# A change to a kernel

A Trainium2 kernel in raw Bass. Each change is traced through the code before it is run; then its result is given, and at the end why.

## The inputs

From the reference program:

~~~python
D_MODEL = 1024
BATCH = 1
SEQ = 256
DEPTH = 2
HEAD_DIM = 64
N_HEADS_A = D_MODEL // (2 * HEAD_DIM)
N_HEADS_B = D_MODEL // (2 * HEAD_DIM)
N_HEADS_C = D_MODEL // (2 * HEAD_DIM)
A_WIDTH = N_HEADS_A * HEAD_DIM
B_WIDTH = N_HEADS_B * HEAD_DIM
HYB_IN = 3 * A_WIDTH + 3 * B_WIDTH + N_HEADS_B
DIFF_QK = 2 * N_HEADS_C * HEAD_DIM
DIFF_V = N_HEADS_C * 2 * HEAD_DIM
D_FF = 2816
CONV_WIDTH = 3
ROPE_THETA = 10000.0
DILATED_PATTERNS = ((128, 1), (512, 4), (2048, 16))
BLOCK_Q = 128
NORM_EPS = 1e-6
SUBLN_EPS = 1e-5
N_EVEN = (DEPTH + 1) // 2
N_ODD = DEPTH // 2
CHUNK = 64
Q_BLOCK = 128
EPS = 1e-6
A_HEADS = 8
A_NOPE = 64
A_ROPE = 32
A_VDIM = 64
A_QLORA = 256
A_KVLORA = 128
B_HEADS = 4
B_DIM = 64
POOL_WINDOWS = (2, 4, 8, 16)
POOL_CH = 64
A_WIDTH_2 = A_HEADS * A_VDIM
B_WIDTH_2 = B_HEADS * B_DIM
C_WIDTH = len(POOL_WINDOWS) * POOL_CH
D_MIX = A_WIDTH_2 + B_WIDTH_2 + C_WIDTH
A_IN = A_QLORA + A_KVLORA + A_ROPE
B_IN = 3 * B_WIDTH_2
D_IN = A_IN + B_IN + C_WIDTH
def setup_inputs(seed=0):
    out = dict(first_inputs(seed))
    for name, value in second_inputs(seed + 1).items():
        if name != "x":
            out[name + "_2"] = value
    return out
def setup_inputs(seed=0):
    import zlib
    import numpy as np
    out = dict(_drawn_inputs(seed))
    spreads = {}
    factors = {'q_norm_g_2': 5.3,
     'kv_norm_g_2': 3.049,
     'final_g_2': 21.821,
     'pool_scale_2': 2.824,
     'b_group_2': 15.222}
    for name, (base, spread) in spreads.items():
        noise = np.random.default_rng([zlib.crc32(name.encode()), seed]).standard_normal(out[name].shape)
        drawn = base * np.exp(spread * noise) if base else spread * noise
        out[name] = __import__('jax').numpy.asarray(drawn.astype(out[name].dtype))
    for name, factor in factors.items():
        out[name] = (out[name] * factor).astype(out[name].dtype)
    return out
~~~

## The kernel

This version passes the check below. Parts that the changes do not touch are left out, as marked.

~~~python
import math
import numpy as np
import concourse.bass as bass
from concourse import mybir
from contextlib import ExitStack
F32 = mybir.dt.float32
F32R = mybir.dt.float32r
ALU = mybir.AluOpType
ACT = mybir.ActivationFunctionType
AX = mybir.AxisListType
P = 128
S = 256
NT = S // P
D = 1024
KT = D // P
HD = 64
# ... lines 17 to 21 left out
EG = NE // NG
DE = 256
LAYERS = 2
CH = 2048
RING = 3
AHEAD = 2
# ... lines 28 to 46 left out
WIDTH = {C_FB: KT * 8}
# ... lines 48 to 54 left out
LANES = NE // 2
# ... lines 56 to 81 left out
SMALL, SMALL_N = _columns([
    ("attn_g", 2 * KT), ("ffn_g", 2 * KT), ("norm1_g", 2 * KT), ("norm2_g", 2 * KT), ("c_g", 2 * 3),
    ("subln", 1), ("conv_b", 2 * FT), ("conv_w", 2 * 3 * FT), ("b_f", 1), ("router_b", 2),
    ("pool_scale", 2 * 256), ("lam", 4 * HD), ("pool_w", 2 * 4 * HD)])
CONST, CONST_N = _columns([
# ... lines 87 to 103 left out
def build(nc, x, stream, router, small, const, fgain, out):
    es = ExitStack()
    with es:
        def sb(name, shape, dt=F32):
            return es.enter_context(nc.sbuf_tensor(name, shape, dt))
        def sem(name):
            return es.enter_context(nc.semaphore(name))
        ring_at = -(-nc.sbuf_base // 32) * 32
        raw = sb("raw", [P, RING, CH])
        wh = sb("w_high", [P, RING, CH], F32R)
        wl = sb("w_low", [P, RING, CH], F32R)
        h = sb("residual", [P, NT, D])
        tok_at = -(-nc.sbuf_base // 32) * 32
        tok = sb("tok", [P, NT, D])
        xh_at = -(-nc.sbuf_base // 32) * 32
        xh = sb("x_high", [P, KT, S], F32R)
        xl = sb("x_low", [P, KT, S], F32R)
        ch_at = -(-nc.sbuf_base // 32) * 32
        ch = sb("c_high", [P, 3, S], F32R)
        cl = sb("c_low", [P, 3, S], F32R)
        qT = sb("qT", [P, 8, S])
        kT = sb("kT", [P, 8, S])
        sT_at = -(-nc.sbuf_base // 32) * 32
        sT = sb("stick_qkT", [P, 4, S])
        v_at = -(-nc.sbuf_base // 32) * 32
        v = sb("v", [P, NT, D])
        qk_tok_at = -(-nc.sbuf_base // 32) * 32
        qk_tok = sb("qk_tok", [P, NT, 512])
# ... lines 132 to 134 left out
        rope_b = sb("rope_b", [P, NT, 512])
# ... lines 136 to 139 left out
        den = sb("den", [P, 16, NT])
        rden = sb("rden", [P, 16, NT])
        sm_at = -(-nc.sbuf_base // 32) * 32
        sm = sb("scores_masked", [P, 2, 384])
        probs_at = -(-nc.sbuf_base // 32) * 32
        probs = sb("probs", [P, 4, 384])
        pr, prT = probs[:, 0:2, :], probs[:, 2:4, :]
# ... lines 147 to 153 stand in the diff
        gl = sb("hid_low", [P, 2, 2, S], F32R)
        sml = sb("small_sb", [P, SMALL_N])
        con = sb("const_sb", [P, CONST_N])
        fg_at = -(-nc.sbuf_base // 32) * 32
        fg = sb("final_gain", [P, D])
        ssq = sb("ssq", [P, NT, 2])
        rstd = sb("rstd", [P, NT])
# ... lines 161 to 173 left out
        spare_q = qk_tok[:, :, :].rearrange("p t d -> p (t d)")
        rw = spare_q[:, 0:384].rearrange("p (j n) -> p j n", j=24)
        rbig = spare_q[:, 512:512 + NT * NE].rearrange("p (t n) -> p t n", t=NT)
        rl = spare_q[:, 384:384 + NT * (NG + NE)].rearrange("p (t n) -> p t n", t=NT)
        rT = spare_q[0:NG + NE, 640:640 + S]
        lanes, share = spare_q[:, 576:576 + NT * LANES], spare_q[:, 960:960 + NT * NE]
        comb = sb("combine", [P, NPAIR])
        def over(name, shape, dt, at):
            return nc.alloc_sbuf_tensor_at(name, shape, dt, offset=at)
        half_at = [[(ring_at if i < 9 else ch_at - 9 * 4 * CH) + (2 * i + half) * 2 * CH for half in range(2)] for i in range(12)]
# ... lines 184 to 189 stand in the diff
        kept = over("routing_kept", [P, NT * (LANES + NE)], F32, c_tok_at + 4 * (2 * P + NT * (P + 2 * NE)))
        pos, share_over = kept[:, 0:NT * LANES], kept[:, NT * LANES:]
        xg = [over(f"slots_x{i}", [P, KT, 4 * CAP], F32, xh_at + i * 4 * KT * 4 * CAP) for i in range(2)]
        pick = over("pick", [P, 2, NT, 4 * CAP], F32R, probs_at)
        spread = over("spread", [P, 3, NT, P], F32R, sm_at)
        ys_high = over("result_high", [P, D], F32R, rope_b_at)
        ys_low = over("result_low", [P, D], F32R, probs_at + 2 * CH)
        hidT = over("hid_turned", [P, 2, P], F32, c_tok_at)
        turner = over("turner", [P, NT, P + 2 * NE], F32R, c_tok_at + 4 * 2 * P)
        m_gate = over("expert_gate", [P, DE], F32, sT_at + 8 * DE)
        m_hidden = over("expert_hid", [P, DE], F32, sT_at + 12 * DE)
        router_raw = rope_a[:, 1, P:P + KT * (NG + NE)]
        router_wh, router_wl = (sb(f"router_{n}", [P, KT * (NG + NE)], F32R) for n in ("high", "low"))
# ... lines 203 to 205 left out
        B = [es.enter_context(nc.psum_tensor(f"bank{i}", [P, 512], F32)) for i in range(8)]
        x_in = [sem(f"x_in{t}") for t in range(NT)]
        head_in, const_in, small_in, fg_in, out_done = map(sem, (
            "const_head_in", "const_in", "small_in", "fg_in", "out_done"))
        half_in = [[sem(f"chunk_in{i}_{part}") for part in range(2)] for i in range(RING)]
        w_high, w_low, chunk_used = map(sem, ("w_high_ready", "w_low_ready", "chunk_used"))
        ssq_ready, rstd_ready, tok_ready = map(sem, ("ssq_ready", "rstd_ready", "tok_ready"))
        pool_step = sem("pool_step")
        t_done, t_high, t_low = map(sem, ("t_done", "t_high_ready", "t_low_ready"))
        h_ready, bank_done = sem("h_ready"), sem("bank_done")
        dve_step, act_step = sem("dve_step"), sem("act_step")
        qk_tok_ready, qk_tr, qkT_ready, v_ready = map(sem, ("qk_tok_ready", "qk_transposed", "qkT_ready", "v_ready"))
        rows_done, fmask_ready = sem("forget_rows_done"), sem("forget_mask_ready")
        f_z, f_neg, f_ln, negc_ready = map(sem, ("forget_z_ready", "forget_neg_ready", "forget_ln_ready", "neg_c_ready"))
# ... lines 220 to 225 stand in the diff
            "expert_silu_ready", "expert_hid_ready", "expert_hid_transposed", "expert_hid_turned"))
        zero_ready = sem("zero_ready")
        slot_in = [[sem(f"expert_part_in{i}_{half}") for half in range(2)] for i in range(SLOTS)]
        part_used = sem("expert_part_used")
        lanes_ready, place_done, pick_ready, turner_ready, spread_done, spread_ready, comb_ready, route_ready = map(sem, (
            "lanes_ready", "places_done", "pick_ready", "turner_ready", "spread_done", "spread_ready", "combine_ready",
            "route_ready"))
        tok_high_ready, tok_low_ready, gx_done, x_even, x_odd = map(sem, (
            "tok_high_ready", "tok_low_ready", "slots_gathered", "slots_even_ready", "slots_odd_ready"))
        ys_half_done, ys_high_ready, ys_ready, sc_done = map(sem, (
            "result_half_done", "result_high_ready", "result_ready", "scatter_done"))
        over_turn = [sem(f"overflow_turn{l}") for l in range(LAYERS)]
        over_in = [sem(f"overflow_chunk_in{l}") for l in range(LAYERS)]
        c_ssq_ready, c_rstd_ready, c_tok_ready, mla_group, mla_q_copied = map(sem, (
            "c_ssq_ready", "c_rstd_ready", "c_tok_ready", "mla_group_done", "mla_q_copied"))
        z_done, na_ready, nexp_ready, ln_ready, sp_ready, cum_done, d_ready, a_ready, spv_done = map(sem, (
            "stick_z_done", "stick_na_ready", "stick_exp_ready", "stick_ln_ready", "stick_sp_ready", "stick_cum_done",
            "stick_d_ready", "stick_a_ready", "stick_pv_done"))
        pool_d, pool_dT, pool_y = map(sem, ("pool_d_done", "pool_dT_ready", "pool_y_done"))
        router_in, router_high, router_low = map(sem, ("router_in", "router_high_ready", "router_low_ready"))
        r_products = sem("router_products_done")
        r_biased, r_done, r_sub, r_exp, r_dif, r_exp2 = map(sem, (
            "router_biased", "router_done", "router_sub_ready", "router_exp_ready", "router_dif_ready", "router_exp2_ready"))
        block = es.enter_context(nc.Block())
        def cs(name, a=0, b=None):
            lo, hi = CONST[name]
            return con[:, lo + a:hi if b is None else lo + b]
        def ps(name, a=0, b=None):
            lo, hi = SMALL[name]
            return sml[:, lo + a:hi if b is None else lo + b]
        ident = cs("ident")
        @block.sync
        def _(sync):
# ... lines 259 to 265 left out
            for c in range(1, RING):
# ... lines 267 to 271 left out
            def load(c):
                u = c % RING
                n = WIDTH.get(c, CH) // 2
                if S_LAYER[1] <= c < S_LAYER[1] + RING:
                    sync.wait_ge(part_used, last_part(u) + 1)
                for part in range(2):
                    cols = slice(part * n, part * n + n)
                    sync.wait_ge(w_low, 2 * c - 2 * RING + part + 1)
                    sync.dma_start(raw[:, u, cols], stream[split_source(c)][:, cols]).then_inc(half_in[u][part], 16)
            def load_part(l, i):
# ... lines 282 to 290 left out
                elif at >= 3 * RING:
                    sync.wait_ge(s_done, 32 + 8 * (l + 1))
                else:
                    final = S_LAYER[l] + C_MOE - 1
                    final -= (final - at) % RING
                    if at < RING:
                        sync.wait_ge(w_low, 2 * final + 2)
                    else:
                        sync.wait_ge(chunk_used, final + 1)
                for half in range(2):
                    c, lo = part_source(l, i, half)
                    sync.dma_start(slot[at][half][:, :], stream[c][:, lo:lo + CH // 2]).then_inc(slot_in[at][half], 16)
            sync.wait_ge(w_low, 2)
            for c in range(RING, S_LAYER[1]):
# ... lines 305 to 312 left out
        def _(pool):
# ... lines 314 to 339 left out
            for l in range(LAYERS):
# ... lines 341 to 346 left out
                link(nc.gpsimd.tensor_scalar(msq[:, 4:8], msq[:, 0:4], 1.0, EPS, ALU.mult, ALU.add))
# ... lines 348 to 357 left out
        def _(act):
# ... lines 359 to 364 left out
            def split(c, off=0):
                u = c % RING
                if S_LAYER[1] <= c < S_LAYER[1] + RING:
                    act.wait_ge(part_used, last_part(RING + u) + 1)
                if c >= RING or not isinstance(off, int):
                    act.wait_ge(chunk_used, off * RING + (c - RING + 1))
                n = WIDTH.get(c, CH) // 2
                for half in range(2):
                    cols = slice(half * n, half * n + n)
                    act.wait_ge(half_in[u][half], (off + c // RING) * 16 + 16)
                    nc.scalar.activation(wh[:, u, cols], raw[:, u, cols], ACT.Copy).then_inc(w_high, 1)
# ... lines 376 to 384 left out
            def high(q, dst, gain, free):
                act.wait_ge(chunk_used, free) if free else None
# ... lines 387 to 400 left out
            def copy_v(c, banks, at, src=None):
                act.wait_ge(chunk_used, c + 1)
                for t in range(NT):
                    nc.scalar.activation(v[:, t, at:at + 512], B[banks + t][:, :], ACT.Copy).then_inc(v_ready, 1)
            def softmaxes(first, heads, between=None):
                for a in heads:
# ... lines 407 to 409 left out
                    for t, lo, hi in ((0, 0, 128), (1, 128, 384)):
                        ins = nc.scalar.activation(pr[:, a % 2, lo:hi], sm[:, a % 2, lo:hi], ACT.Exp,
                                                   bias=nmax[:, a, t:t + 1], scale=-1.0,
# ... lines 413 to 416 left out
            def head_squares(a):
                if a % 2 and a >= 3:
                    j = (a - 3) // 2
                    act.wait_ge(o_done, 16 + 2 * j + 2)
                    for t in range(NT):
                        ins = nc.scalar.activation((rope_a, rope_b)[j // 4][:, t, (j % 4) * P:(j % 4 + 1) * P],
# ... lines 423 to 425 left out
            def projections(c0, qk_first, first):
                for g in range(6):
                    c = c0 + 2 * g
                    split(c + AHEAD)
# ... lines 430 to 434 left out
                    split(c + 1 + AHEAD)
                    if g >= 4:
                        copy_v(c + 1, 2 * (g % 2), 512 * (g - 4))
            def plain(c0, n):
                for c in range(c0, c0 + n):
                    split(c + AHEAD)
# ... lines 441 to 453 stand in the diff
                    act.wait_ge(conv_ready, fi * 2 + 2)
                    nc.scalar.activation(gate[:, u, :], conv[:, u, :], ACT.Silu).then_inc(silu_ready, 1)
                def high_part(fi, u, buf, free):
                    act.wait_ge(hid_ready, fi + 1)
                    if free is not None:
                        act.wait_ge(chunk_used, free)
# ... lines 460 to 468 stand in the diff
                        c = c0 + 2 + 3 * j
                        for u in range(2):
                            fi = i * 4 + (f0 + 2 + 2 * j + u)
# ... lines 472 to 478 stand in the diff
            def moe(l):
                p0, q0 = l * NPAIR, l * NQUAD
                def slots_even(g, j, bank):
                    act.wait_ge(gx_done, 4 * (l * NG + g) + j + 1)
                    for kk in range(2):
                        k = 2 * j + kk
                        ins = nc.scalar.activation(xg[g % 2][:, k, :], bank[:, kk * 4 * CAP:(kk + 1) * 4 * CAP],
                                                   ACT.Copy, scale=ps("norm2_g", l * KT + k, l * KT + k + 1))
# ... lines 487 to 518 left out
                with act.If(overflow):
                    turn_is = over_turn[l]
                    act.wait_ge(turn_is, 2)
                    for k in range(KT):
                        ins = nc.scalar.activation(xg[0][:, k, :], B[k // 2][:, (k % 2) * S:(k % 2 + 1) * S], ACT.Copy,
                                                   scale=ps("norm2_g", l * KT + k, l * KT + k + 1))
# ... lines 525 to 539 left out
            high(T_L0, xh, lambda k: ps("attn_g", k, k + 1), 0)
            split(1)
            split(AHEAD)
            act.wait_ge(chunk_used, C_FB + 1)
            nc.scalar.activation(f_w[0], B[2][0:8, 0:S], ACT.Identity,
                                 bias=sml[0:8, SMALL["b_f"][0]:SMALL["b_f"][1]]).then_inc(f_z, 1)
            act.wait_ge(f_neg, 1)
            link(nc.scalar.activation(f_w[2], f_w[1], ACT.Exp))
            nc.scalar.activation(f_w[3], f_w[2], ACT.Ln, bias=1.0).then_inc(f_ln, 1)
            projections(C_HYB, 0, 0)
            softmaxes(0, range(2, 16))
            high(T_L0O, xh, one, C_HYB_OUT)
            plain(C_HYB_OUT, 3)
            rms(1, True)
            high(T_F0, xh, lambda k: ps("ffn_g", k, k + 1), C_FFN[0])
            split(C_FFN[0] - 1 + AHEAD)
            glu(0)
            rms(2)
            high(T_L1, xh, lambda k: ps("attn_g", KT + k, KT + k + 1), C_DIFF)
# ... lines 559 to 563 left out
            high(T_L1O, xh, lambda k: gain_sub[:, 0:1], C_DIFF_OUT)
            plain(C_DIFF_OUT, 3)
            rms(3, True)
            high(T_F1, xh, lambda k: ps("ffn_g", KT + k, KT + k + 1), C_FFN[1])
            split(C_FFN[1] - 1 + AHEAD)
            glu(1)
            rms(4)
            for l in range(LAYERS):
                c0 = S_LAYER[l]
                rms(5 + 2 * l)
                high(t_layer(l, 0), xh, lambda k: ps("norm1_g", l * KT + k, l * KT + k + 1), c0)
                plain(c0, 2)
                act.wait_ge(chunk_used, c0 + 2)
# ... lines 577 to 587 left out
                def stick(function, first, n, ready, done, x, **kw):
                    for i in range(first, first + n):
                        act.wait_ge(ready, 4 * l + i + 1)
                        nc.scalar.activation(x[:, i, :], x[:, i, :], function, **kw).then_inc(done, 1)
                def mla_plain(i, at, with_v):
                    first = MLA_BANKS[i % 2]
                    act.wait_ge(*((mla_group, 2 * l + i // 2 + 1) if i % 2 == 0 else (chunk_used, c0 + C_UQ + i // 2 + 1)))
# ... lines 595 to 640 left out
        def _(dve):
            step = [0]
            tt, ts, stt = nc.vector.tensor_tensor, nc.vector.tensor_scalar, nc.vector.scalar_tensor_tensor
# ... lines 644 to 647 left out
            def split(c, off=0):
                u = c % RING
                if S_LAYER[1] <= c < S_LAYER[1] + RING:
                    dve.wait_ge(part_used, last_part(2 * RING + u) + 1)
                n = WIDTH.get(c, CH) // 2
                for half in range(2):
                    cols = slice(half * n, half * n + n)
                    dve.wait_ge(w_high, off * (2 * RING) + (2 * c + half + 1))
                    tt(wl[:, u, cols], raw[:, u, cols], wh[:, u, cols].bitcast(F32), ALU.subtract).then_inc(w_low, 1)
# ... lines 657 to 674 left out
            def rope(n, c, banks, cos, sin):
                dve.wait_ge(chunk_used, c + 1)
                for t in range(NT):
# ... lines 678 to 681 left out
                    b = rope_b[:, t, :].rearrange("p (a d) -> p a d", a=8)
# ... lines 683 to 687 left out
                    tt(qk_tok[:, t, :], rope_a[:, t, :], rope_b[:, t, :], ALU.add).then_inc(qk_tok_ready, 1)
            def scaled(n, c, banks, parts):
                dve.wait_ge(chunk_used, c + 1)
                for t in range(NT):
                    dve.wait_ge(qk_tr, 2 * (n - 1) + t + 1)
                    for a, b, f in parts:
                        ins = ts(qk_tok[:, t, a:b], B[banks + t][:, a:b], f, None, ALU.mult)
                    ins.then_inc(qk_tok_ready, 1)
            def attention(first, n, masks, scale, dv, diff, between=None, score_bank=0, turned_bank=6):
                def scores(a):
# ... lines 698 to 700 left out
                    for t, lo, hi in ((0, 0, 128), (1, 128, 384)):
                        ins = nc.vector.tensor_tensor_reduce(
                            sm[:, a % 2, lo:hi], B[score_bank + a % 2][:, lo:hi], masks(a)[:, lo:hi], -scale, 3e38,
                            ALU.add, ALU.min, nmax[:, a, t:t + 1])
# ... lines 705 to 717 left out
                def outputs(a):
# ... lines 719 to 722 left out
                    for t in range(NT):
# ... lines 724 to 726 left out
                        if diff and a % 2:
                            ins = stt(o, z, rden[:, a, t:t + 1], o, ALU.mult, ALU.add)
# ... lines 729 to 757 left out
            def add_bank(t, half, c):
# ... lines 759 to 761 left out
                else:
                    dve.wait_ge(chunk_used, c + 1)
                cols = slice(half * 512, half * 512 + 512)
                tt(h[:, t, cols], h[:, t, cols], B[2 * half + t][:, :], ALU.add).then_inc(h_ready, 1)
            def out_projection(c0, more=True):
                split(c0 + AHEAD)
                split(c0 + 1 + AHEAD)
                for half in range(2):
                    add_bank(0, half, None)
                    add_bank(1, half, c0 + 2 * half + 1)
                    if half == 0 and more:
                        split(c0 + 2 + AHEAD)
# ... lines 774 to 804 stand in the diff
                for t, half in ((0, 0), (0, 1), (1, 0), (1, 1)):
                    add_bank(t, half, c if t and half else None)
            def route(l):
                A3 = lambda j, n: rw[:, j, 0:NT * n].rearrange("p (t e) -> p t e", t=NT)
                col = lambda j: rw[:, j, 0:NT]
                wide = lambda j, n: col(j).unsqueeze(2).broadcast_to([P, NT, n])
                io = lambda name, n: cs(name, 0, n).unsqueeze(1).broadcast_to([P, NT, n])
# ... lines 812 to 815 left out
                def one_hot(src, best, eq, at, dst, n):
                    link(tt(A3(eq, n), src, wide(best, n), ALU.is_equal))
                    link(stt(A3(eq, n), A3(eq, n), -64.0, io("iota", n), ALU.mult, ALU.add))
                    link(nc.vector.tensor_reduce(col(at), A3(eq, n), AX.X, ALU.min))
# ... lines 820 to 826 left out
                bias = sml[0:n, SMALL["router_b"][0] + l:SMALL["router_b"][0] + l + 1]
                ts(rT, B[0][0:n, 0:S], bias, None, ALU.add).then_inc(r_biased, 1)
# ... lines 829 to 832 left out
                link(nc.vector.tensor_reduce(col(0), g_log, AX.X, ALU.max))
# ... lines 834 to 837 left out
                link(nc.vector.tensor_reduce(A3(8, EG), rbig[:, :, :].rearrange("p t (g e) -> p t e g", g=NG), AX.X, ALU.add))
                link(nc.vector.tensor_reduce(col(9), A3(8, EG), AX.X, ALU.max))
                link(one_hot(A3(8, EG), 9, 3, 4, 10, EG))
                link(stt(A3(11, EG), A3(10, EG), NEG, A3(8, EG), ALU.mult, ALU.add))
                link(nc.vector.tensor_reduce(col(14), A3(11, EG), AX.X, ALU.max))
# ... lines 843 to 846 left out
                link(nc.vector.tensor_reduce(lane, both, AX.XY, ALU.max))
# ... lines 848 to 853 left out
                link(stt(pos, B[1][:, 0:NT * LANES], 1.0, lanes, ALU.add, ALU.mult))
                picks(0)
                dve.wait_ge(r_exp, l + 1)
                link(nc.vector.tensor_reduce(col(18), A3(2, NG), AX.X, ALU.add))
                link(nc.vector.reciprocal(col(18), col(18)))
                dve.wait_ge(r_exp2, l + 1)
                link(ts(col(19), col(13), 1.0, None, ALU.add))
# ... lines 861 to 865 left out
                link(tt(A3(22, EG), A3(22, EG), A3(23, EG), ALU.add))
# ... lines 867 to 870 left out
            def picks(g):
                for t in range(NT):
                    lo = t * LANES + 4 * g
                    ins = tt(pick[:, g % 2, t, :].rearrange("p (e j) -> p e j", e=4),
                             cs("slot", 1, CAP + 1).unsqueeze(1).broadcast_to([P, 4, CAP]),
                             pos[:, lo:lo + 4].unsqueeze(2).broadcast_to([P, 4, CAP]), ALU.is_equal)
                ins.then_inc(pick_ready, 1)
            def moe(l):
                p0, q0 = l * NPAIR, l * NQUAD
                def slots_odd(g, j, bank):
                    dve.wait_ge(gx_done, 4 * (l * NG + g) + j + 1)
                    gain = ps("norm2_g", l * KT + 2 * j, l * KT + 2 * j + 2).unsqueeze(2).broadcast_to([P, 2, 4 * CAP])
                    tt(xg[g % 2][:, 2 * j:2 * j + 2, :], bank[:, :].rearrange("p (k s) -> p k s", k=2), gain,
                       ALU.mult).then_inc(x_odd, 1)
                def combined(q):
                    dve.wait_ge(spread_ready, q0 + q + 1)
                    turned = B[1 if q else 2][:, 0:NT * (P + 2 * NE)].rearrange("p (t n) -> p t n", t=NT)
                    for half in range(2):
                        rows, at = slice(half * CAP, (half + 1) * CAP), P + 2 * (4 * q + 2 * half)
                        parts = turned[rows, :, at:at + 4].rearrange("p t (i x) -> p i t x", i=2)
                        ins = nc.vector.tensor_reduce(comb[rows, 2 * q:2 * q + 2], parts, AX.XY, ALU.add)
                    ins.then_inc(comb_ready, 1)
                def add():
                    for half in range(2):
                        dve.wait_ge(sc_done, 2 * (q0 + NQUAD) - 1 + half)
                        for t in range(NT):
                            cols = slice(half * 512, half * 512 + 512)
                            tt(h[:, t, cols], h[:, t, cols], B[4 + 2 * half + t][:, :], ALU.add)
# ... lines 899 to 910 left out
                for p in range(NPAIR):
# ... lines 912 to 914 left out
                    stt(m_hidden[:, :], m_gate[:, :], comb[:, p:p + 1], B[0][:, DE:2 * DE], ALU.mult, ALU.mult).then_inc(m_hid, 1)
# ... lines 916 to 944 left out
            def gained(n, ready):
                dve.wait_ge(fg_in, 16 * ready)
                for t in range(NT):
                    dve.wait_ge(rstd_ready, 2 * n + t + 1)
                    stt(h[:, t, :], h[:, t, :], rstd[:, t:t + 1], fg[:, :], ALU.mult, ALU.mult).then_inc(h_ready, 2)
# ... lines 950 to 959 left out
            for j in range(2):
                lo = SMALL["lam"][0] + 2 * j * HD
# ... lines 962 to 966 left out
            stt(f_w[1], f_w[0], -1.0, f_w[0], ALU.mult, ALU.min).then_inc(f_neg, 1)
# ... lines 968 to 974 left out
            def forget_masks(first):
                for i in range(first, first + 4):
# ... lines 977 to 980 left out
                    tt(forget_mask[i][:, P:384], rows, cs("causal", P, 384), ALU.add).then_inc(fmask_ready, 1)
# ... lines 982 to 1026 left out
            for l in range(LAYERS):
# ... lines 1028 to 1037 left out
                for t in range(NT):
# ... lines 1039 to 1044 left out
                    tt(kr_tok[:, t, :], rope_a[:, t, 0:32], rope_b[:, t, 0:32], ALU.add).then_inc(c_tok_ready, 1)
                scaled(n, c0 + 3, 2, [(0, 256, HD ** -0.5), (256, 512, 1.0)])
                low(t_layer(l, 1), cl, ch, lambda k: ps("c_g", l * 3 + k, l * 3 + k + 1))
                def stick_masked(first):
                    for i in range(first, first + 2):
                        dve.wait_ge(z_done, 4 * l + i + 1)
                        link(tt(zm[:, i, :], B[4 + i % 2][:, 0:384], cs("strict"), ALU.add))
                        stt(sw[:, i, :], zm[:, i, :], -1.0, zm[:, i, :], ALU.mult, ALU.min).then_inc(na_ready, 1)
# ... lines 1053 to 1082 left out
                for i in range(4):
                    dve.wait_ge(ln_ready, 4 * l + i + 1)
                    stt(sw[:, i, :], zm[:, i, :], 0.0, sw[:, i, :], ALU.max, ALU.add).then_inc(sp_ready, 1)
# ... lines 1086 to 1111 left out
        def _(pe):
            mm = nc.tensor.matmul
            def product(o, ah, al, bh, bl, start, stop, **kw):
                mm(o, ah, bh, start=start, stop=False, **kw)
                mm(o, ah, bl, start=False, stop=False, **kw)
                return mm(o, al, bh, start=False, stop=stop, **kw)
            def low_half(c, half, off=0):
                pe.wait_ge(w_low, off * (2 * RING) + (2 * c + half + 1))
            def group(c0, n, banks, width, q=None, done=None):
                kt = KT // n
                for j in range(n):
# ... lines 1123 to 1135 left out
                    ins.then_inc(chunk_used, 1)
                    yield j
            def narrow(high, low, width, o, q):
                for k in range(KT):
                    lo = k * width
# ... lines 1141 to 1161 left out
            def transposes(q, src, need, nk=KT, sem=None):
                pe.wait_ge(tok_ready if sem is None else sem, need)
# ... lines 1164 to 1169 left out
            def ready(q):
                pe.wait_ge(t_low, T_BASE[q + 1])
            def qk_transposes(n, width=P, src=qk_tok):
# ... lines 1173 to 1180 left out
            def forget_rows(first):
# ... lines 1182 to 1185 left out
                for i in range(first, first + 4):
                    row = ident[0:8, i:i + 1].broadcast_to([8, P])
                    ins = mm(B[4 + i // 2 % 2][:, i % 2 * S:(i % 2 + 1) * S], row, f_w[4], start=True, stop=True)
# ... lines 1189 to 1208 left out
            def attention(first, n, operands, v_of, dv, between=None, score_bank=0, turned_bank=6):
                def scores(a):
# ... lines 1211 to 1214 left out
                    for lo, hi, t in ((0, 128, 0), (128, 384, 1)):
                        ins = mm(o[:, lo:hi], q[:, t * P:(t + 1) * P], k[:, 0:hi - lo], start=True, stop=True)
# ... lines 1217 to 1224 left out
                def values(a):
# ... lines 1226 to 1230 left out
                    mm(z[:, 0:dv], pt[:, 0:P], v_of(a, 0), start=True, stop=True)
                    mm(z[:, dv:2 * dv], pt[:, P:2 * P], v_of(a, 0), start=True, stop=False)
                    mm(z[:, dv:2 * dv], pt[:, 2 * P:3 * P], v_of(a, 1), start=False, stop=True).then_inc(pv_done, 1)
# ... lines 1234 to 1251 left out
            def down(c, off, buf, last, first=False):
                u = c % RING
                for t in range(NT):
                    for half in range(2):
                        for k in range(2):
                            if t == 0 and half == 0:
                                low_half(c, k, off)
                            lo = k * D + half * 512
                            ins = product(B[2 * half + t][:, :], gh[:, buf, k, t * P:(t + 1) * P],
                                          gl[:, buf, k, t * P:(t + 1) * P], wh[:, u, lo:lo + 512], wl[:, u, lo:lo + 512],
                                          first and k == 0, last and k == 1, skip_group_check=True)
                        if last and not (t and half):
                            ins.then_inc(bank_done, 1)
                ins.then_inc(chunk_used, 1)
            def glu(l):
                c0 = C_FFN[l]
# ... lines 1268 to 1274 stand in the diff
                            if g == 0 and k % (KT // 2) == 0:
                                low_half(c, k // (KT // 2), off)
# ... lines 1277 to 1284 stand in the diff
                    for u in range(2):
                        up(i * 4 + (f0 + 2 + 2 * j + u), u, c + u, i * 2)
                    pe.wait_ge(g_low, i * 4 + (f0 + 2 * j + 2))
                    down(c + 2, i * 2, j, False, isinstance(i, int) and j == 0)
                up(f0, 0, c0, 0, (T_F0, T_F1)[l])
                up(f0 + 1, 1, c0 + 1, 0)
                for j in range(2):
# ... lines 1292 to 1295 left out
                pe.wait_ge(g_low, f0 + FT)
                down(c0 + 3 * NFB - 1, 0, 0, True)
            def moe(l):
# ... lines 1299 to 1301 left out
                def gather(g, j, o, sources):
                    for kk in range(2):
                        k = 2 * j + kk
                        for src in sources:
                            for t in range(NT):
                                ins = mm(o[:, kk * 4 * CAP:(kk + 1) * 4 * CAP], src[:, t, k * P:(k + 1) * P],
                                         pick[:, g % 2, t, :], start=kk == 0 and t == 0 and src is tok_high,
                                         stop=t == NT - 1 and src is tok_low, skip_group_check=True)
# ... lines 1310 to 1318 left out
                def spreads(q, lumps):
# ... lines 1320 to 1326 left out
                    for t in range(NT):
                        ins = mm(B[1 if q else 2][:, t * w:(t + 1) * w], pick[:, q // 2 % 2, t, (q % 2) * P:(q % 2 + 1) * P],
                                 turner[:, t, :], start=True, stop=True)
                    ins.then_inc(spread_done, 1)
                def up(p):
# ... lines 1332 to 1336 left out
                    for j in range(4):
# ... lines 1338 to 1341 left out
                        for kk in range(2):
                            k = 2 * j + kk
                            for half in range(2):
                                x_of = slice((p // 2 % 2 * 2 + half) * CAP, (p // 2 % 2 * 2 + half + 1) * CAP)
                                ins = mm(B[0][half * CAP:(half + 1) * CAP, :], xg[p // 4 % 2][:, k, x_of],
                                         w[half][:, kk * 512:(kk + 1) * 512],
                                         start=k == 0, stop=k == KT - 1)
# ... lines 1349 to 1354 left out
                def down(p):
# ... lines 1356 to 1363 left out
                    for k, col in ((0, 0), (1, 0), (0, 1), (1, 1)) if last else ((0, 0), (0, 1), (1, 0), (1, 1)):
# ... lines 1365 to 1369 left out
                        for half in range(2):
                            rows = slice(half * CAP, (half + 1) * CAP)
                            ins = mm(B[2 + col][rows, :], hidT[:, k, rows], w[half][:, col * 512:(col + 1) * 512],
# ... lines 1373 to 1377 left out
                def scatter(q, half):
                    pe.wait_ge(ys_ready, 2 * (q0 + q) + half + 1)
                    cols = slice(half * 512, (half + 1) * 512)
                    for t in range(NT):
                        o, to_tokens = B[4 + 2 * half + t][:, :], spread[:, q % 3, t, :]
                        mm(o, to_tokens, ys_high[:, cols], start=q == 0, stop=False, skip_group_check=True)
                        ins = mm(o, to_tokens, ys_low[:, cols], start=False, stop=q == NQUAD - 1, skip_group_check=True)
                    ins.then_inc(sc_done, 1)
                def clear_sums():
                    for half in range(4):
                        for j in range(4):
                            mm(B[4 + half][:, j * P:(j + 1) * P], zero[:, :], zero[:, :], start=True, stop=False,
                               skip_group_check=True)
# ... lines 1391 to 1397 left out
                mm(o[2], cs("ones"), chosen[1], start=False, stop=True).then_inc(place_done, 1)
# ... lines 1399 to 1423 left out
                with pe.If(overflow):
# ... lines 1425 to 1436 left out
                    with pe.Fori(0, NE) as e:
                        pe.wait_ge(over_in[l], e * 48 + 48)
                        for t in range(NT):
# ... lines 1440 to 1450 left out
                            for half in range(2):
                                for k in range(2):
                                    lo = k * D + half * 512
# ... lines 1454 to 1464 left out
            narrow(wh[:, C_FB, :], wl[:, C_FB, :], 8, B[2], T_L0).then_inc(chunk_used, 1)
# ... lines 1466 to 1486 left out
            for l in range(LAYERS):
# ... lines 1488 to 1499 left out
                def stick_scores(first):
                    for i in range(first, first + 2):
# ... lines 1502 to 1507 left out
                        mm(b[:, S:384], k[:, P:S], q[:, P:S], start=True, stop=True).then_inc(z_done, 1)
# ... lines 1509 to 1518 left out
                def latent_q(g):
                    u = (c0 + C_UQ) % RING
                    for t in range(NT):
                        for k in range(2):
                            if g == 0 and t == 0:
                                low_half(c0 + C_UQ, k)
                            lo = k * 768 + g * 384
# ... lines 1526 to 1528 left out
                    ins.then_inc(chunk_used if g else mla_group, 1)
                def latent_kv(g):
# ... lines 1531 to 1533 left out
                    for t in range(NT):
                        lo = g * 512
                        ins = product(B[MLA_BANKS[g] + t][:, :], ch[:, 2, t * P:(t + 1) * P], cl[:, 2, t * P:(t + 1) * P],
                                      wh[:, u, lo:lo + 512], wl[:, u, lo:lo + 512], True, True)
                    ins.then_inc(chunk_used if g else mla_group, 1)
# ... lines 1539 to 1552 left out
                def other_mixers(a):
                    if a == 0:
                        pe.wait_ge(qkT_ready, 2 * (n + 5))
                        for g in range(4):
                            o = B[6 + g // 2][0:HD, (g % 2) * S:(g % 2 + 1) * S]
                            col = 768 + g * HD
                            mm(o, v[:, 0, col:col + HD], cs("pool", g * 384, g * 384 + S), start=True, stop=False,
                               skip_group_check=True)
# ... lines 1561 to 1563 left out
                    if a == 3:
                        pe.wait_ge(pool_dT, l + 1)
                        for t in range(NT):
                            for g in range(4):
                                lo = SMALL["pool_w"][0] + (l * 4 + g) * HD
# ... lines 1569 to 1572 left out
                        for i in range(4):
                            pe.wait_ge(a_ready, 4 * l + i + 1)
                            lo, col = i * HD, 512 + i * HD
# ... lines 1576 to 1609 left out
def _constants():
    f = np.float32
    con = np.zeros((P, CONST_N), f)
    def put(name, a):
        lo, hi = CONST[name]
# ... lines 1615 to 1659 left out
def _stream(a):
# ... lines 1661 to 1667 left out
        for lo, hi in groups:
# ... lines 1669 to 1672 left out
    halves = [(0, 512), (512, 1024)]
# ... lines 1674 to 1683 left out
    for l in range(LAYERS):
# ... lines 1685 to 1690 left out
        c0 = C_LAYER[l]
# ... lines 1692 to 1695 left out
        for e in range(NE):
            gate, up, down = (a[k][l, e // EG, e % EG] for k in ("w_gate_2", "w_up_2", "w_down_2"))
# ... lines 1698 to 1706 left out
def _small(a):
    small = np.zeros((P, SMALL_N), np.float32)
    def put(name, part):
        lo, hi = SMALL[name]
# ... lines 1711 to 1744 left out
~~~

## The check

Each version is built for the chip and then run in the instruction-level simulator with its race detector on. The run must end, and the outputs must be finite and agree with the reference within bounds. A version can fail by a data race, a semaphore race, a deadlock, NaN or inf, wrong values, a read of memory that it has not written, or a refusal by the build. The simulator fills memory that was never written with NaN and refuses most reads of bytes that still belong to an earlier tile. The race detector takes semaphore waits and drains, with what follows from them, as order. Queue order serves between TensorE's matmuls and transposes, except in the row-tile case below; on another engine it does not order a compute instruction's write after an earlier compute instruction's read, whatever the distance. It also counts as data races, when nothing orders them, two engines on one PSUM bank and 32-partition quadrant, reads included; two matmuls from different row tiles of one tiling mode into one bank and quadrant; and two Pool instructions in which different Q7 cores both read or both write the same 16 partitions, the cores being counted from each operand's start partition. A wait on an engine's compute instruction covers its earlier compute instructions. Most reads of SBUF or PSUM bytes last written under another tensor's name are refused, padding included.

## Change 1, to the kernel above

~~~diff
--- before.py
+++ after.py
@@ -147,7 +147,8 @@
         zm, sw = sb("stick_z", [P, 4, 384]), probs
         mla_tok = (qk_tok[:, :, 0:384], c_tok)
         conv, gate = rope_a[:, :, 0:S], rope_a[:, :, S:2 * S]
-        hid = rope_b[:, :, 0:S]
+        hid, gate_sum = rope_b[:, :, 0:S], rope_b[:, :, S:2 * S]
+        up_sum = qk_tok[:, :, 0:S]
         dT = rope_b[0:HD, :, :].rearrange("p t d -> p (t d)").rearrange("p (g s) -> p g s", g=4)
         gh_at = -(-nc.sbuf_base // 32) * 32
         gh = sb("hid_high", [P, 2, 2, S], F32R)
@@ -184,6 +185,7 @@
         half_at += [[tok_at, tok_at + 2 * CH], [probs_at + 4 * CH, qk_tok_at], [fg_at, rope_a_at]]
         slot = [[over(f"expert_part{i}_{half}", [P, CH // 2], F32, half_at[i][half]) for half in range(2)]
                 for i in range(SLOTS)]
+        x_both = over("x_high_low", [P, 2, KT, S], F32R, xh_at)
         over_chunk = [over(f"overflow_chunk{j}", [P, CH], F32, half_at[RING + j][0]) for j in range(3)]
         tok_high = over("tok_high", [P, NT, D], F32R, v_at)
         tok_low = over("tok_low", [P, NT, D], F32R, gh_at)
@@ -220,6 +222,7 @@
         s_done, nm_ready, p_ready, p_tr, pT_ready, pv_done, o_done = map(sem, (
             "scores_done", "neg_max_ready", "probs_ready", "probs_transposed", "probsT_ready", "pv_done", "o_done"))
         hss_ready, hrs_ready, lam_sum, lam_exp = map(sem, ("head_ssq_ready", "head_rstd_ready", "lam_sum", "lam_exp"))
+        gate_sum_ready, up_sum_ready = sem("gate_sum_ready"), sem("up_sum_ready")
         conv_init, conv_ready, silu_ready, hid_ready, g_high, g_low = map(sem, (
             "conv_init", "conv_ready", "silu_ready", "hid_ready", "hid_high_ready", "hid_low_ready"))
         m_silu, m_hid, m_tr, m_turned = map(sem, (
@@ -441,13 +444,13 @@
             def glu(l):
                 c0 = C_FFN[l]
                 nc_b, nc_w = SMALL["conv_b"][0] + l * FT, SMALL["conv_w"][0] + l * 3 * FT
-                def tile(f, fi, u, c, off, lookahead):
-                    act.wait_ge(chunk_used, off * RING + (c + 1))
+                def tile(f, fi, u, off, lookahead):
+                    act.wait_ge(gate_sum_ready, fi + 1)
                     if not isinstance(f, int) or f >= 2 or l:
                         act.wait_ge(hid_ready, fi - 1)
                     wcol = sml[:, bass.ds(f + (nc_w + 2 * FT), 1)]
                     bcol = sml[:, bass.ds(f + nc_b, 1)]
-                    nc.scalar.activation(conv[:, u, :], B[4 + u][:, 0:S], ACT.Identity, bias=bcol,
+                    nc.scalar.activation(conv[:, u, :], gate_sum[:, u, :], ACT.Identity, bias=bcol,
                                          scale=wcol).then_inc(conv_init, 1)
                     if lookahead is not None:
                         split(lookahead, off)
@@ -460,9 +463,9 @@
                     nc.scalar.activation(gh[:, buf, u, :], hid[:, u, :], ACT.Copy).then_inc(g_high, 1)
                 f0 = l * FT
                 plain(c0, 1)
-                tile(0, f0, 0, c0, 0, c0 + 1 + AHEAD)
+                tile(0, f0, 0, 0, c0 + 1 + AHEAD)
                 high_part(f0, 0, 0, c0)
-                tile(1, f0 + 1, 1, c0 + 1, 0, None)
+                tile(1, f0 + 1, 1, 0, None)
                 high_part(f0 + 1, 1, 0, c0)
                 with act.Fori(0, (NFB - 1) // 2) as i:
                     for j in range(2):
@@ -472,7 +475,7 @@
                             f = i * 4 + (2 + 2 * j + u)
                             if u == 0:
                                 split(c + AHEAD, i * 2)
-                            tile(f, fi, u, c + u, i * 2, c + 1 + AHEAD if u == 0 else None)
+                            tile(f, fi, u, i * 2, c + 1 + AHEAD if u == 0 else None)
                             high_part(fi, u, (1 + j) % 2, i * 6 + (c - 3))
                         split(c + 2 + AHEAD, i * 2)
                 plain(c0 + 3 * NFB - 1, 1)
@@ -774,31 +777,37 @@
             def glu(l):
                 c0 = C_FFN[l]
                 cw = SMALL["conv_w"][0] + l * 3 * FT
-                def tile(f, fi, u, buf):
+                def tile(f, fi, u, c, off, buf):
+                    g, b = B[4 + 2 * u], B[5 + 2 * u]
+                    dve.wait_ge(chunk_used, off * RING + (c + 1))
+                    for bank, total, ready in ((g, gate_sum, gate_sum_ready), (b, up_sum, up_sum_ready)):
+                        halves = bank[:, :].rearrange("p (x s) -> p s x", x=2)
+                        nc.vector.tensor_reduce(total[:, u, :], halves, AX.X, ALU.add).then_inc(ready, 1)
                     w0 = sml[:, bass.ds(f + cw, 1)]
                     w1 = sml[:, bass.ds(f + (cw + FT), 1)]
                     dve.wait_ge(conv_init, fi + 1)
-                    stt(conv[:, u, 1:S], B[4 + u][:, 0:S - 1], w1, conv[:, u, 1:S], ALU.mult, ALU.add)\
+                    stt(conv[:, u, 1:S], gate_sum[:, u, 0:S - 1], w1, conv[:, u, 1:S], ALU.mult, ALU.add)\
                         .then_inc(conv_ready, 1)
                     dve.wait_ge(conv_ready, fi * 2 + 1)
-                    stt(conv[:, u, 2:S], B[4 + u][:, 0:S - 2], w0, conv[:, u, 2:S], ALU.mult, ALU.add)\
+                    stt(conv[:, u, 2:S], gate_sum[:, u, 0:S - 2], w0, conv[:, u, 2:S], ALU.mult, ALU.add)\
                         .then_inc(conv_ready, 1)
                     dve.wait_ge(silu_ready, fi + 1)
-                    tt(hid[:, u, :], gate[:, u, :], B[4 + u][:, S:2 * S], ALU.mult).then_inc(hid_ready, 1)
+                    dve.wait_ge(up_sum_ready, fi + 1)
+                    tt(hid[:, u, :], gate[:, u, :], up_sum[:, u, :], ALU.mult).then_inc(hid_ready, 1)
                     dve.wait_ge(g_high, fi + 1)
                     tt(gl[:, buf, u, :], hid[:, u, :], gh[:, buf, u, :].bitcast(F32), ALU.subtract).then_inc(g_low, 1)
                 f0 = l * FT
                 plain(c0, 1)
                 split(c0 + 1 + AHEAD)
-                tile(0, f0, 0, 0)
-                tile(1, f0 + 1, 1, 0)
+                tile(0, f0, 0, c0, 0, 0)
+                tile(1, f0 + 1, 1, c0 + 1, 0, 0)
                 with dve.Fori(0, (NFB - 1) // 2) as i:
                     for j in range(2):
                         c = c0 + 2 + 3 * j
                         split(c + AHEAD, i * 2)
                         split(c + 1 + AHEAD, i * 2)
                         for u in range(2):
-                            tile(i * 4 + (2 + 2 * j + u), i * 4 + (f0 + 2 + 2 * j + u), u, (1 + j) % 2)
+                            tile(i * 4 + (2 + 2 * j + u), i * 4 + (f0 + 2 + 2 * j + u), u, c + u, i * 2, (1 + j) % 2)
                         split(c + 2 + AHEAD, i * 2)
                 plain(c0 + 3 * NFB - 1, 1)
                 c = c0 + 3 * NFB - 1
@@ -1268,7 +1277,7 @@
                 f0 = l * FT
                 def up(fi, u, c, off, q=None):
                     if u is not None and (not isinstance(off, int) or c >= c0 + 2):
-                        pe.wait_ge(hid_ready, fi - 1)
+                        pe.wait_ge(up_sum_ready, fi - 1)
                     s = c % RING
                     for g in range(2):
                         for k in range(KT):
@@ -1277,8 +1286,11 @@
                             lo = k * 2 * P + g * P
                             if q is not None and g == 0:
                                 pe.wait_ge(t_low, T_BASE[q] + max(k, 2) + 1)
-                            ins = product(B[4 + u][:, g * S:(g + 1) * S], wh[:, s, lo:lo + P], wl[:, s, lo:lo + P],
-                                          xh[:, k, :], xl[:, k, :], k == 0, k == KT - 1)
+                            o = B[4 + 2 * u + g]
+                            mm(o[:, :], wh[:, s, lo:lo + P], x_both[:, :, k, :], start=k == 0, stop=k == KT - 1,
+                               skip_group_check=True)
+                            ins = mm(o[:, 0:S], wl[:, s, lo:lo + P], xh[:, k, :], start=False, stop=k == KT - 1,
+                                     skip_group_check=True)
                     ins.then_inc(chunk_used, 1)
                 def turn(i, j):
                     c = c0 + 2 + 3 * j
~~~

### Trace

1. Diff in order.
   - Names: `gate_sum` is `rope_b[:, :, S:2*S]` and `up_sum` is `qk_tok[:, :, 0:S]`.
   - `x_both` is a new tensor "x_high_low", [P, 2, KT, S] F32R, placed at `xh_at`.
   - Semaphores `gate_sum_ready` and `up_sum_ready` are added.
   - ACT `tile`: waits `gate_sum_ready` instead of `chunk_used`, and reads `gate_sum` instead of `B[4+u]`. The calls lose their `c` argument.
   - DVE `tile`: waits `chunk_used`, reduces banks 4+2u and 5+2u into the two sums, and the convolution and product read the sums.
   - PE `up`: waits `up_sum_ready`. Its output is `B[4+2*u+g]`, with one 512-column matmul on `x_both` and one 256-column matmul on `xh`.

2. Address of `x_both`. `xh` is [P, 8, 256] F32R, 8*256*4 = 8192 bytes per partition, a multiple of 32. `xl` is allocated directly after it, so it starts at xh_at + 8192. `x_both[:, 0, k, :]` covers the bytes of `xh[:, k, :]`, and `x_both[:, 1, k, :]` those of `xl[:, k, :]`. The total is 16384 bytes and ends where `xl` ends. Geometry is right and no new space is taken.

3. Shapes and legality. The moving operand `x_both[:, :, k, :]` has 2*256 = 512 columns, with steps of 2048 and 1 elements inside the partition. The output `o[:, :]` has 512 fp32, one bank. The Trainium skill (PSUM, the four rules) allows 512 columns per matmul. The output AP is 2-D and the moving AP 3-D with equal counts; whether the builder compares forms is not printed, so no refusal is claimed. `halves` is [P, 256, 2] reduced on X to [P, 256], which matches `total[:, u, :]`. Each reduce has one PSUM input and fp32 SBUF output, legal for VectorE.

4. Are the accumulation bits right? At k=0 the first matmul has start=True over the whole bank. The `wl` matmul then adds with start=False on columns 0 to 255. At k=7 both stop, which has no effect on data. Columns 0..255 hold wh*xh + wl*xh and columns 256..511 hold wh*xl. Their sum is the former three-term product, in a different order of fp32 additions. Each g has its own bank, so no second start clears an open group. Values would agree.

5. Bank reuse. u=0 uses banks 4 and 5, u=1 uses 6 and 7; `down` writes `B[2*half+t]`, banks 0 to 3. First trips (l=0): fi=0 and 1 have no reuse wait, since c is c0 and c0+1. For i=0, fi=2 waits `up_sum_ready >= 1`, which is tile 0's second reduce; its gate reduce is earlier on the same engine and covered. A middle trip, i=3, j=1, u=1: fi = 17 waits 16, tile 15 having the same u. Last in layer 0 (FT = 22): fi=21 waits 20, tile 19. For layer 1, f0=22: fi=24 waits 23, tile 22. The counts fit.

6. Entering `glu`: do the transposes still hold banks 4 to 7? Bank 4 is first written at u=0, g=0 after `t_low >= T_BASE[q]+3`, as formerly. Bank 5 is now written at g=1, after the k=7 wait for eight `t_low` increments. Banks 6 and 7 come later still. The bank choice in `transposes` is left out, but a wait on all eight copies stands ahead of the three newly timed banks.

7. SBUF sums. DVE writes `gate_sum` and increments; ACT waits fi+1 and reads. DVE waits `conv_init >= fi+1` before its own reads, and the conv_init instruction follows ACT's wait on the gate reduce, so the same-engine read is ordered too. The hid product waits `up_sum_ready >= fi+1`.
   Overwrite two tiles later: ACT's read is closed by `conv_init`. DVE's reads by both `stt` are closed through `conv_ready`, ACT's SiLU and `silu_ready`. The read of `up_sum` is closed by `hid_ready`, ACT's `gh` copy and `dve.wait_ge(g_high, fi + 1)`.

8. Deadlock? ACT's tile 0 waits on DVE's gate reduce, which waits `chunk_used >= c0+1`. DVE's prior `split(c0+1+AHEAD)` waits `w_high` for chunk c0+3, but ACT issues that split only inside `tile(0, ..., c0 + 1 + AHEAD)`, after `gate_sum_ready >= 1`. So DVE sits in `split(c0+1+AHEAD)` before reaching tile 0's reduce. The order, printed:
   - DVE: `plain(c0, 1)`, then `split(c0 + 1 + AHEAD)` with `dve.wait_ge(w_high, 2*(c0+3)+1)`, then `tile(0, ...)`, where the first increment of `gate_sum_ready` is made.
   - ACT: `plain(c0, 1)` issues split(c0+2). `tile(0, f0, 0, 0, c0+1+AHEAD)` first waits `gate_sum_ready >= 1`, and only later runs `split(lookahead, off)` for c0+3.
   Could an earlier ACT split supply those two increments? `w_high` gains two per chunk; after `plain(c0, 1)` the highest chunk split is c0+2, giving 2*(c0+3) increments. DVE's wait needs 2*(c0+3)+1. The preceding `split(C_FFN[0]-1+AHEAD)` is c0+1 only. No printed line supplies the missing increment, and ACT is an in-order queue. A cycle follows: ACT waits for DVE's reduce, DVE waits for ACT's split. Formerly ACT waited `chunk_used`, which PE supplied, and so no cycle existed.

9. Who wrote the bytes read under "x_high_low"? `high(T_F0, xh, ...)` writes through `xh`, and the low parts belong to `xl`. No changed line writes `x_both`. PE's first `up(f0, 0, c0, ...)` reads `x_both[:, :, 0, :]` once t_low and the halves of chunk c0 are ready. These bytes were last written under "x_high" and "x_low", which the check refuses. That is a read fault at the first new matmul.

10. Which is met first? PE's `up(f0, 0, c0, ...)` needs chunk c0 split, done before either engine blocks in step 8, and `t_low`, from unchanged code. So PE executes the `x_both` read while ACT and DVE are running into their cycle; the simulator refuses that read before it can run out of ready instructions. A cycle would come first only if the build itself searched for it; raw semaphores are run in the simulator.

11. Weighing. Both faults are certain on every schedule. The foreign-name read at the first FFN matmul of layer 0 precedes the stop of ACT and DVE. The forecast is a refused read, with the hang behind it.

Verdict before the run: it reads memory that it has not written, or goes out of bounds (chance of passing: 3 in 100).

### Result

The version read memory that it had not written, or went out of bounds.

~~~text
RuntimeError: Attempt to read data for sbuf tensor x_high_low_79 (id: 75) accessed memory that's potentially conflicting with
  - x_high (line 108, 
~~~

## Trying a fix

Step 9: the message refuses x_high_low_79 (id 75) against x_high (line 108, then cut). The three names need one allocation, with xh and xl as views. Step 8's cycle needs ACT's lookahead split ahead of its gate_sum_ready wait; that keeps DVE's split order.

~~~diff
--- before.py
+++ after.py
@@ -117,6 +117,6 @@
         tok = sb("tok", [P, NT, D])
         xh_at = -(-nc.sbuf_base // 32) * 32
-        xh = sb("x_high", [P, KT, S], F32R)
-        xl = sb("x_low", [P, KT, S], F32R)
+        x_both = sb("x_high_low", [P, 2, KT, S], F32R)
+        xh, xl = x_both[:, 0, :, :], x_both[:, 1, :, :]
         ch_at = -(-nc.sbuf_base // 32) * 32
         ch = sb("c_high", [P, 3, S], F32R)
@@ -186,5 +186,4 @@
         slot = [[over(f"expert_part{i}_{half}", [P, CH // 2], F32, half_at[i][half]) for half in range(2)]
                 for i in range(SLOTS)]
-        x_both = over("x_high_low", [P, 2, KT, S], F32R, xh_at)
         over_chunk = [over(f"overflow_chunk{j}", [P, CH], F32, half_at[RING + j][0]) for j in range(3)]
         tok_high = over("tok_high", [P, NT, D], F32R, v_at)
@@ -446,4 +445,6 @@
                 nc_b, nc_w = SMALL["conv_b"][0] + l * FT, SMALL["conv_w"][0] + l * 3 * FT
                 def tile(f, fi, u, off, lookahead):
+                    if lookahead is not None:
+                        split(lookahead, off)
                     act.wait_ge(gate_sum_ready, fi + 1)
                     if not isinstance(f, int) or f >= 2 or l:
@@ -453,6 +454,4 @@
                     nc.scalar.activation(conv[:, u, :], gate_sum[:, u, :], ACT.Identity, bias=bcol,
                                          scale=wcol).then_inc(conv_init, 1)
-                    if lookahead is not None:
-                        split(lookahead, off)
                     act.wait_ge(conv_ready, fi * 2 + 2)
                     nc.scalar.activation(gate[:, u, :], conv[:, u, :], ACT.Silu).then_inc(silu_ready, 1)
~~~

Writes and reads now carry one name, at unchanged addresses and with the same 16384 bytes. ACT's split of c0+3 waits chunk_used >= c0+1, which PE supplies without DVE's sums, so DVE can reach its reduce; the loop keeps that order. The risks are a left-out use of xh or xl that needs a tensor rather than a view, a left-out reader of the borrowed scratch, and the 3-D moving operand against a 2-D output. They look modest. Chance of passing: 80 in 100.

The patched version passed the check.

The run confirms that the shared allocation ends the refused read and that the run ends with ACT's split moved up; it was not run on a chip. For the name, the patch gives writer and reader one owner at unchanged bytes, which concerns the check alone. For the cycle, no wait is removed: the split now stands ahead of the `gate_sum_ready` wait, which breaks a real circular wait. No hunk was tested alone. ACT's `conv_init` activation now stands behind its lookahead split; nothing else is given up.

## Why change 1 failed

The rule for the read comes from the check as stated: most reads of bytes last written under another tensor's name are refused. Before the change each matmul read `xh` and `xl` under the names that had written them.

For this fault only the checker objects: the bytes are the right ones, and the `t_low` waits stand before the read, though the lines writing `xl` are left out.

The rule for the cycle is that an engine's queue is in order, so a wait must not stand ahead of an increment that its own producer needs. Before the change ACT waited on PE's `chunk_used` there, and PE did not need that split. The failing version's semaphore cycle would hang a chip (not run).

The trace in hindsight. The forecast of a failure by a refused read was right, and by the right cause: step 9 decided it, after step 2 had settled the addresses. Recounted: FT = 2816 / 128 = 22 and five loop trips, so the last tile fi = 21 waits 20; fi = 17 waits 16. In step 8 ACT has made 2 * (c0 + 3) increments of `w_high` when DVE wants one more. No run shows that cycle, since the read came first. The patched version breaks it by issuing the split before the `gate_sum_ready` wait, and its run ended. DVE's `plain` body and the `t_low` writers are left out. That the read would come before the cycle, as step 10 holds, is borne out by the message; its remark on a build-time search was a guess.

To carry over. When a change adds an overlay to read two neighbouring tensors as one operand, check under which name the bytes were last written; correct addresses and semaphores do not satisfy this check. When a producer is moved to another engine, compare every wait that stands ahead of it there with the increments that the consumer makes only after its own wait.
